# A change to a kernel

A Trainium2 kernel in raw Bass. Each change is traced through the code before it is run; then its result is given, and at the end why.

## The inputs

From the reference program:

~~~python
D_MODEL = 1024
BATCH = 1
SEQ = 128
DEPTH = 2
DEC_BATCH = 1
DEC_SEQ = 512
PAST_LEN = 128
GRID_W = 64
Q_BLOCK = 128
ROPE_BASE = 10000.0
NORM_EPS = 1e-6
HA = 4
DA = 64
HB = 4
NOPE = 64
ROPE_B = 32
VB = 128
Q_LORA = 192
KV_LORA = 128
HC = 8
NC = 64
W_LORA = 64
A_LORA = 64
G_LORA = 128
WKV_LN_EPS = 64e-5
WKV_DECAY_SCALE = 0.606531
HD = 8
PD = 64
G_SSM = 2
NS = 64
CHUNK = 128
D_INNER = HD * PD
CONV_CH = D_INNER + 2 * G_SSM * NS
F_FF = 2816
A_COLS = 3 * HA * 2 * DA
B_COLS = Q_LORA + KV_LORA + ROPE_B
C_COLS = 3 * HC * NC + 2 * W_LORA + 2 * A_LORA + G_LORA
D_COLS = D_INNER + CONV_CH + HD
MIX_WIDTH = HA * 2 * DA + HB * VB
kernel_name = 'hybrid_diffusion_trunk_step'
~~~

The reference program's inputs, by name, type and shape:

~~~text
x_prompt: float32 [1, 128, 1024]
x_sample: float32 [1, 512, 1024]
cache_l0_k: float32 [1, 4, 128, 128]
cache_l0_v: float32 [1, 4, 128, 128]
cache_l0_ckv: float32 [1, 128, 128]
cache_l0_kpe: float32 [1, 128, 32]
state_l1_wkv_fwd: float32 [1, 8, 64, 64]
state_l1_wkv_bwd: float32 [1, 8, 64, 64]
state_l1_ssm_fwd: float32 [1, 8, 64, 64]
state_l1_ssm_bwd: float32 [1, 8, 64, 64]
c: float32 [1, 1024]
c_ctx: float32 [1024]
ada_w_0: float32 [1024, 6144]
ada_b_0: float32 [6144]
norm1_0: float32 [1024]
norm2_0: float32 [1024]
ffn_up_0: float32 [1024, 5632]
ffn_conv_w_0: float32 [3, 5632]
ffn_conv_b_0: float32 [5632]
ffn_down_0: float32 [2816, 1024]
l0_w_in: float32 [1024, 1888]
l0_lambda_q1: float32 [64]
l0_lambda_k1: float32 [64]
l0_lambda_q2: float32 [64]
l0_lambda_k2: float32 [64]
l0_subln: float32 [128]
l0_q_norm: float32 [192]
l0_w_uq: float32 [192, 384]
l0_kv_norm: float32 [128]
l0_w_ukv: float32 [128, 768]
l0_w_out: float32 [1024, 1024]
ada_w_1: float32 [1024, 6144]
ada_b_1: float32 [6144]
norm1_1: float32 [1024]
norm2_1: float32 [1024]
ffn_up_1: float32 [1024, 5632]
ffn_conv_w_1: float32 [3, 5632]
ffn_conv_b_1: float32 [5632]
ffn_down_1: float32 [2816, 1024]
l1_w_in: float32 [1024, 3208]
l1_mu: float32 [1920]
l1_w0: float32 [2, 512]
l1_w2: float32 [2, 64, 512]
l1_a0: float32 [2, 512]
l1_a2: float32 [2, 64, 512]
l1_g2: float32 [128, 512]
l1_k_k: float32 [512]
l1_k_a: float32 [512]
l1_r_k: float32 [8, 64]
l1_ln_w: float32 [512]
l1_ln_b: float32 [512]
l1_conv_w: float32 [3, 768]
l1_conv_b: float32 [768]
l1_A_log: float32 [2, 8]
l1_dt_bias: float32 [2, 8]
l1_D: float32 [2, 8]
l1_gnorm: float32 [512]
l1_w_out: float32 [1024, 1024]
norm_f: float32 [1024]
~~~

## The kernel

This version passes the check below. Parts that the changes do not touch are left out, as marked.

~~~python
import math
from contextlib import ExitStack
import numpy as np
import concourse.bass as bass
from concourse import mybir
F32 = mybir.dt.float32
F32R = mybir.dt.float32r
ALU = mybir.AluOpType
ACT = mybir.ActivationFunctionType
AXX = mybir.AxisListType.X
P = 128
D = 1024
# ... lines 13 to 21 left out
QK = NOPE + ROPE
# ... lines 23 to 25 left out
DEC = 0.606531
EPS = 1e-6
ADA_FIRST = 4
RING = 2
BATCH = (24 - ADA_FIRST) // 2
COND0 = 2 * (BATCH - 1)
SLOT = 4096
# ... lines 33 to 35 left out
def param_columns():
    at, n = {}, 0
    for name, w in ([("cond", 2 * KT)] +
# ... lines 39 to 44 left out
        at[name] = n
        n += w
    return at, n
def const_columns():
    at, n = {}, 0
    for name, w in (("ident", P), ("blk", P), ("rotA", P), ("rotB", P), ("cosA", NL), ("sinA", NL),
                    ("cosB", NL), ("sinB", NL), ("gmask", 2 * P), ("wmask", 2 * P), ("wlev", 12 * 64),
                    ("id64", 64), ("reset65", 650), ("reset", NT), ("sel6", 6 * P), ("rmask", 8)):
        at[name] = (n, w)
        n += w
    return at, n
def build(nc, t_in, t_out):
    PC, NPAR = param_columns()
    CC, NCON = const_columns()
    ctx = ExitStack()
    with ctx:
        def sb(name, n, dt=F32):
            return ctx.enter_context(nc.sbuf_tensor(name, [P, n], dt))
        def sem(name):
            return ctx.enter_context(nc.semaphore(name))
        ps_all = ctx.enter_context(nc.psum_tensor("ps", [P, 8 * 512], F32))
        def bank(b, n=512, p0=0, p1=P):
            return ps_all[p0:p1, 512 * b:512 * b + n]
# ... lines 68 to 71 left out
        def rounded(name, over, at, n):
            return nc.alloc_sbuf_tensor_at(name, [P, n], F32R, offset=place[over] + 4 * at)
# ... lines 74 to 111 left out
        def plan():
            def ada(l, b):
                blocks.append(("ada", kblock(t_in[f"ada_w_{l}"], 512 * b, 512 * b + 512)))
            for l in range(2):
# ... lines 116 to 118 left out
                win = t_in[f"l{l}_w_in"]
# ... lines 120 to 126 left out
                for b in range(2):
                    blocks.append(("wout", kblock(t_in[f"l{l}_w_out"], 512 * b, 512 * b + 512)))
                up, down = t_in[f"ffn_up_{l}"], t_in[f"ffn_down_{l}"]
# ... lines 130 to 150 left out
        S = {}
        def sg(name):
            if name not in S:
                S[name] = sem(name)
            return S[name]
# ... lines 156 to 169 left out
        def mm(pe, out, lhsT, rhs, first=True, last=True):
            return pe.matmul(out, lhsT, rhs, start=first, stop=last)
        def project(pe, pair, lhs, rhs, nk, p1=P, toks=SEG, p0=0, before=None):
            for k in range(nk):
                if before is not None:
                    before(k)
                for a, b in toks:
                    ins = mm(pe, ps_all[p0:p1, 1024 * pair + a:1024 * pair + b], lhs(k), rhs(k, a, b),
                             k == 0, k == nk - 1)
            return ins
        def pair_ap(pair, a=0, b=NT, p0=0, p1=P):
            return ps_all[p0:p1, 1024 * pair + a:1024 * pair + b]
        CUT = 3 * P
        EARLY, LATE = ((0, CUT),), ((CUT, NT),)
        def spair(pair, a=0, b=NT, p0=0, p1=P, cut=NT // 2):
            o = 1024 * pair + 512 - cut
            return ps_all[p0:p1, o + a:o + b]
        def project_split(pe, pair, wh, wl, xh, xl, nk, before=None, p1=P, toks=HALF, cut=NT // 2):
# ... lines 188 to 257 left out
        def root(i, heads):
            return small[:, 110 + 10 * (i % 2):110 + 10 * (i % 2) + NCH * heads]
        def token_sums(pe, pair, squares, col, first, last):
            heads = col.shape[1]
            for c in range(NCH):
                ins = pe.matmul(ps_all[:, 1024 * pair + heads * c:1024 * pair + heads * c + heads], squares[:, P * c:P * c + P], col,
                                start=first and c == 0, stop=last, skip_group_check=True)
            return ins
        spread_rows = lambda half: stat[:, NT * half:NT * half + NT] if half < 2 else sqb[:, 0:NT]
        def spread(dve, i, half, heads):
            to = spread_rows(half).rearrange("p (c e x) -> p c e x", c=NCH, e=heads)
            r = root(i, heads).rearrange("p (c e) -> p c e", c=NCH)
            return dve.tensor_copy(to, r.unsqueeze(3).to_broadcast([P, NCH, heads, P // heads]))
        def turn_back(pe, pair, half):
            for c in range(NCH):
                ins = pe.transpose(ps_all[:, 1024 * pair + P * c:1024 * pair + P * c + P],
# ... lines 274 to 281 left out
        def norm_act(act, shift):
# ... lines 283 to 285 left out
            act.activation(root(0, 1), bank(6, NCH), ACT.Sqrt, bias=small[:, 16:17], scale=1.0 / D)\
# ... lines 287 to 345 left out
        def part_sum(pe, s, p):
            a, b = PARTS[p]
            for i, m in enumerate((6, 7)):
# ... lines 349 to 353 left out
                for c in range(a // P, b // P):
                    ins = pe.matmul(bank(6 + p)[:, c - a // P:c - a // P + 1], tile(sqb, i)[:, P * c:P * c + P], ones[:, 0:1],
                                    start=i == 0 and c == a // P, stop=i == 1, skip_group_check=True)
# ... lines 357 to 363 left out
        def part_root(act, s, p):
            a, b = PARTS[p]
            act.wait_ge(sg("norm_sum"), part_sem(s, p))
            act.activation(small[:, 110 + a // P:110 + b // P], bank(6 + p, (b - a) // P), ACT.Sqrt, bias=small[:, 16:17],
                           scale=1.0 / D).then_inc(sg("norm_root"), 1)
# ... lines 369 to 420 left out
        def out_w_lo(dve, b, part):
# ... lines 422 to 425 left out
            at = SLOT * (n % RING) + w * part
            dve.tensor_tensor(wl_b[:, at:at + w], ring[:, at:at + w],
                              wh_b[:, SLOT * b + w * part:SLOT * b + w * part + w].bitcast(F32), ALU.subtract)\
                .then_inc(sg("w_lo"), 1)
        def wout0_pe(pe):
            s, units = 0, res_units(0)
            v = lambda buf, at: buf[:, at:at + SLOT].rearrange("p (k c) -> p k c", k=KT)
# ... lines 433 to 573 left out
        def w_lo_dve(dve, l, f, part, parts):
# ... lines 575 to 578 left out
            at = SLOT * (n % RING) + w * part
            dve.tensor_tensor(wl_b[:, at:at + w], ring[:, at:at + w],
# ... lines 581 to 645 left out
        def ffn_act(act, l, shift):
            for m in range(FT):
                for half in range(2):
# ... lines 649 to 652 left out
                    act.activation(tile(cacc, 2 * (m % 2) + half), spair(n % 3, cut=up_cut(n)), ACT.Identity,
                                   bias=pc(f"ffn_b{l}", half * FT + m), scale=cw(l, 1, half * FT + m))\
# ... lines 655 to 757 left out
        def m0_w_hi(act, j, part):
# ... lines 759 to 765 left out
            at = SLOT * (i % RING) + w * part
            act.activation(m0_hi[j][:, w * part:w * part + w], ring[:, at:at + w], ACT.Copy).then_inc(sg("in_hi"), 1)
        def m0_w_lo(dve, j, part):
            w = m0_w(j) // 4
            dve.wait_ge(sg("in_hi"), 4 * (j - 1) + part + 1)
            at = SLOT * (m0_block[j] % RING) + w * part
            dve.tensor_tensor(wl_b[:, at:at + w], ring[:, at:at + w], m0_hi[j][:, w * part:w * part + w].bitcast(F32),
# ... lines 773 to 858 left out
        def mix0_act(act):
# ... lines 860 to 863 left out
            for m in range(8):
                act.wait_ge(sg("m0_prod"), n + 1)
                psum = lambda a, b: pair_ap(n % 3, a, b) if m < 4 else spair(n % 3, a, b)
                if m < 4:
                    act.activation(q(m), psum(0, NT), ACT.Copy, scale=DA ** -0.5).then_inc(sg("m0_copied"), 1)
# ... lines 869 to 902 left out
            def low_root(k):
                _, mat, scale, eps, _ = low_norms[2][k]
                act.wait_ge(sg("st_sum"), 2 + k)
                act.activation(root(k, 1), bank(6, NCH), ACT.Sqrt, bias=small[:, eps:eps + 1], scale=scale).then_inc(sg("st_root"), 1)
            squares(0)
            for tt in range(5):
# ... lines 909 to 917 left out
                elif tt == 3:
                    act.wait_ge(sg("lam_sum"), 1)
                    act.activation(small[:, 28:30], bank(5, 2), ACT.Exp).then_inc(sg("lam_exp"), 1)
# ... lines 921 to 1061 left out
        def att_act(act, g):
# ... lines 1063 to 1065 left out
            def exps(u, s):
# ... lines 1067 to 1075 left out
                act.activation(pb, pair_ap(i % 2, 0, w), ACT.Exp, bias=small[:, c:c + 1],
                               accum_out=small[:, c + 4:c + 5]).then_inc(sg(x + "exp"), 1)
            def out(hd):
                act.wait_ge(sg(x + "values"), latent_at(hd))
                act.activation(merged(4 * g + hd, 0, NL), bank(6), ACT.Copy).then_inc(sg(x + "out"), 1)
# ... lines 1081 to 1219 left out
        def up0_query_act(act, hd):
            act.wait_ge(sg("u0_prod"), hd + 1)
            act.activation(q_b[0:QK, NT * hd:NT * hd + NT], pair_ap(hd % 2, 0, NT, 0, QK), ACT.Copy,
                           scale=QK ** -0.5).then_inc(sg("u0_copied"), 1)
# ... lines 1224 to 1263 left out
        def up0_act(act):
# ... lines 1265 to 1269 left out
            act.activation(sub_rows, pair_ap(3), ACT.Sqrt, bias=small[:, 16:17], scale=1.0 / P).then_inc(sg("head_root"), 1)
# ... lines 1271 to 1313 left out
        def in_rounded(q):
            if q == 0:
                at = SLOT * (in_block[0] % RING) + SLOT // 2
                return wl_b[:, at:at + in_w(0)]
# ... lines 1318 to 1324 left out
        def in_lo(dve, q):
            i, w = in_block[q], in_w(q)
            dve.wait_ge(sg("in_hi"), 12 + q + 1)
            at = SLOT * (i % RING)
            dve.tensor_tensor(wl_b[:, at:at + w], ring[:, at:at + w], in_rounded(q).bitcast(F32),
# ... lines 1330 to 1334 left out
        def mix1_pe(pe):
            n = 0
            for q, cols in enumerate(IN_COLS):
# ... lines 1338 to 1356 left out
                for m in range(cols):
# ... lines 1358 to 1371 left out
                    for j in KK_AT.get(n - 2, ()):
                        pe.wait_ge(sg("head_sq"), 4 + j + 1)
                        for k in range(NCH):
                            ins = pe.matmul(bank(6)[:, 10 * j + 2 * k:10 * j + 2 * k + 2], tile(sqb, j % 2)[:, P * k:P * k + P], blk2,
                                            start=j == 0 and k == 0, stop=True, skip_group_check=True)
# ... lines 1377 to 1389 left out
        def first_bend(act, i):
            act.wait_ge(sg("wkv_lora"), i + 1)
            half = lambda b: bank(b, 320).rearrange("p (c t) -> p c t", c=5)
            act.activation(sw65[:, 5 * i:5 * i + 5, 1:65], half(6), ACT.Tanh, bias=hb_b[:, 0:1], scale=0.5)\
                .then_inc(sg("low_ready"), 1)
            act.activation(c10(agx_b)[:, 5 * i:5 * i + 5, :], half(7), ACT.Tanh, bias=hb_b[:, 8:9], scale=0.5)\
# ... lines 1396 to 1421 left out
        def softplus_act(act):
            act.wait_ge(sg("sp_abs"), 1)
            act.activation(spa[0:104, :], spa[0:104, :], ACT.Exp, scale=-1.0).then_inc(sg("dt_steps"), 1)
# ... lines 1425 to 1427 left out
        def mix1_act(act):
            act.activation(small[0:56, EXPA:EXPA + 1], pc("A_log", 0, 1, 0, 56), ACT.Exp).then_inc(sg("dt_steps"), 1)
            act.wait_ge(sg("mu_ready"), 1)
            for n in range(26):
# ... lines 1432 to 1440 left out
                act.activation(tile(buf, t), spair(n % 3), ACT.Identity, bias=b, scale=w1).then_inc(sg("p1_centre"), 1)
# ... lines 1442 to 1450 left out
                for j in KK_AT.get(n, ()):
# ... lines 1452 to 1455 left out
                    act.activation(tile(sqb, j % 2), k_(j), ACT.Square, scale=pc("k_k", j)).then_inc(sg("head_sq"), 1)
# ... lines 1457 to 1492 left out
        def mix1_dve(dve, ch):
# ... lines 1494 to 1500 left out
            for at, name in ((0, "w0"), (8, "a0")):
                ch(dve.tensor_scalar(hb_b[:, at:at + 8], pc(name, 0, 8), 0.5, None, ALU.mult))
# ... lines 1503 to 1538 left out
        btok, tokD, de_b = tk(5 * P), tk(5 * 40), tk(16)
# ... lines 1540 to 1544 left out
        sst = tk(2 * 256)
# ... lines 1546 to 1548 left out
        M_b, _, er_b, ct_b = tk(2 * 1024), tk(2 * 512), tk(2 * 512), tk(2 * 512)
# ... lines 1550 to 1553 left out
        er = lambda u: er_b[:, 512 * (u % 3):512 * (u % 3) + 512] if u % 3 < 2 else work[:, 2048:2560]
        xde_b = work[:, SSD0:SSD0 + 2 * 512]
        xtok = merged_b[:, 0:5 * 512]
# ... lines 1557 to 1571 left out
        def ssd_prep_dve(dve, ch):
            for c, (_, mixed, second) in enumerate(PREP_BANKS):
                dve.wait_ge(sg("ssd_tok"), c + 1)
                dve.tensor_copy(gram_b[:, c, 0, :], bank(mixed)[:, 256:384])
                dve.tensor_copy(gram_b[:, c, 1, :], bank(second, P)).then_inc(sg("ssd_grcp"), 1)
                for t in PREP_SKIP[c]:
                    dve.tensor_scalar(merged(4 + t), tile(xs_b, t), small[:, DSUM + t:DSUM + t + 1], None, ALU.mult)\
                        .then_inc(sg("ssd_skip"), 1)
            dve.wait_ge(sg("ssd_grcp"), 5)
            dve.wait_ge(sg("p1_silu"), 10)
        def ssd_prep_act(act):
            for c, (tokens, mixed, _) in enumerate(PREP_BANKS):
                act.wait_ge(sg("ssd_tok"), c + 1)
                act.activation(xtok[:, 512 * c:512 * c + 512], bank(tokens), ACT.Copy)
                act.wait_ge(sg("ssd_grcp"), c + 1)
                act.activation(btok[:, P * c:P * c + P], bank(mixed)[:, 0:P], ACT.Copy)
                act.activation(tokD[:, 40 * c:40 * c + 40], bank(mixed)[:, P:P + 40], ACT.Copy).then_inc(sg("ssd_tokcp"), 1)
                if c == 0:
                    act.activation(de_b[:, 0:1], ones[:, 0:1], ACT.Exp)
        def ssd_prep_pe(pe):
            pe.wait_ge(sg("dq_ready"), 1)
            pe.wait_ge(sg("dt_steps"), 4)
            pe.wait_ge(sg("p1_silu"), 10)
            first_lora(pe, 1)
            for c, (tokens, mixed, second) in enumerate(PREP_BANKS):
                if c == 0:
                    pe.wait_ge(sg("p1_done"), 25)
                elif c == 1:
                    pe.wait_ge(sg("low_ready"), 5)
                else:
                    pe.wait_ge(sg("ssd_tokcp"), c - 1)
                    if c == 2:
                        pe.wait_ge(sg("p1_done"), 26)
                for t in range(4):
                    pe.transpose(bank(tokens)[:, P * t:P * t + P], tile(xs_b, t, P * c, P * c + P), ident[:, :])
                pe.transpose(bank(mixed)[:, 0:P], bc_b[:, P * c:P * c + P], ident[:, :])
                mm(pe, bank(mixed)[:, P:P + 40], dq_b[0:104, P * c:P * c + P], dt_turn)
                for g in range(2):
                    p0 = 64 * g
                    ins = mm(pe, bank(mixed)[:, 256:384] if g == 0 else bank(second, P),
                             bc_b[p0:p0 + 64, P * c:P * c + P], bc_b[p0:p0 + 64, NT + P * c:NT + P * c + P])
                ins.then_inc(sg("ssd_tok"), 1)
            pe.wait_ge(sg("ssd_never"), 1)
        def ssd_pe(pe):
            def decays(u):
                d, c = UNITS[u]
                pe.wait_ge(sg("ssd_rows"), EXP_ORDER.index(c) + 1)
                if u >= 2:
                    pe.wait_ge(sg("ssd_exp"), u - 1)
                else:
                    pe.wait_ge(sg("ssd_tokcp"), 4)
                for half in range(2):
                    to = bank(2 * (u % 2) + half)
                    pe.matmul(to, ident_r[:, :], never_r[:, 512 * d:512 * d + 512], start=True, stop=False, skip_group_check=True)
                    ins = pe.matmul(to, sel_r[:, P * (3 * d + half):P * (3 * d + half) + P], exp_r[c][:, :],
                                    start=False, stop=True, skip_group_check=True)
                ins.then_inc(sg("ssd_seg"), 1)
            def rows(u):
                d, c = UNITS[u]
                if u == 0:
                    pe.wait_ge(sg("ssd_tokcp"), 5)
                else:
                    pe.wait_ge(sg("ssd_er"), u)
                mm(pe, bank(4), sel_r[:, P * (3 * d + 2):P * (3 * d + 3)], exp_r[c][:, :]).then_inc(sg("ssd_acum"), 1)
            def back(u):
                d, c = UNITS[u]
# ... lines 1638 to 1662 stand in the diff
            rows(0)
            decays(1)
            for u in range(10):
                if u + 1 < 10:
                    rows(u + 1)
                if u + 2 < 10:
                    decays(u + 2)
                back(u)
        def ssd_act(act):
            for u in range(10):
                d, c = UNITS[u]
                x = u % 2
                end = P - 1 if d == 0 else 0
                M3 = M_b[:, 1024 * x:1024 * x + 1024].rearrange("p (h t) -> p h t", t=P)
                act.wait_ge(sg("ssd_acum"), u + 1)
                if u >= 3:
                    act.wait_ge(sg("ssd_state"), u - 2)
                    act.wait_ge(sg("ssd_ct"), u - 2)
                act.activation(er(u), bank(4), ACT.Exp).then_inc(sg("ssd_er"), 1)
                act.wait_ge(sg("ssd_seg"), u + 1)
                if u >= 2:
                    act.wait_ge(sg("ssd_y"), u - 1)
                    act.wait_ge(sg("ssd_xde"), u - 1)
                for hd in range(8):
                    ins = act.activation(M3[:, hd, :], ps_all[:, 1024 * x + P * hd:1024 * x + P * hd + P], ACT.Exp,
                                         bias=tokD[:, 40 * c + 32 * d + hd:40 * c + 32 * d + hd + 1])
# ... lines 1689 to 1701 stand in the diff
                d, c = UNITS[u]
                x = u % 2
                pool.wait_ge(sg("ssd_er"), u + 1)
                by_r = lambda b: b.rearrange("p (r t) -> p r t", t=P)
                pool.tensor_tensor(by_r(ct_b[:, 512 * x:512 * x + 512]), by_r(er(u)), bc_b[:, NT + P * c:NT + P * c + P].unsqueeze(1).to_broadcast([P, 4, P]),
                                   ALU.mult).then_inc(sg("ssd_ct"), 1)
                pool.wait_ge(sg("ssd_ct"), u + 1)
                pool.wait_ge(sg("ssd_de"), u + 1)
                if u >= 2:
                    pool.wait_ge(sg("ssd_s"), u - 1)
# ... lines 1712 to 1721 stand in the diff
                dve.wait_ge(sg("ssd_de"), u + 1)
                M = M_b[:, 1024 * (u % 2):1024 * (u % 2) + 1024].rearrange("p (g r t) -> p g r t", g=2, r=4)
                dve.tensor_tensor(M, M, gram_b[:, c, :, :].unsqueeze(2).to_broadcast([P, 2, 4, P]), ALU.mult).then_inc(sg("ssd_m"), 1)
            def back(u):
                d, c = UNITS[u]
                x = u % 2
                end = P - 1 if d == 0 else 0
                if u == 0:
# ... lines 1730 to 1736 stand in the diff
                    dve.wait_ge(sg("ssd_yread"), u + 1)
                    dve.tensor_tensor(od, od, zg_b[:, :].rearrange("p (f n) -> p f n", n=NT)[:, :, P * c:P * c + P], ALU.mult)
                dve.wait_ge(sg("ssd_s"), u + 1)
                if u in (6, 7):
                    dve.memset(sst[:, 256 * d:256 * d + 256], 0.0).then_inc(sg("ssd_state"), 1)
                    return
# ... lines 1743 to 1749 stand in the diff
                if u < 10:
# ... lines 1751 to 1757 stand in the diff
                        .then_inc(sg("wkv_scan"), 1)
                if u == 7:
                    dve.wait_ge(sg("wkv_scan"), 1)
                    r = small[:, KK_ROOT:KK_ROOT + 10].rearrange("p (c e) -> p c e", c=NCH)
                    dve.tensor_copy(spread_of(0).rearrange("p (c e x) -> p c e x", c=NCH, e=2),
                                    r.unsqueeze(3).to_broadcast([P, NCH, 2, 64])).then_inc(sg("wkv_spread"), 1)
            dve.wait_ge(sg("ssd_state"), 10)
        NC, CL, JOBS = NT // 64, 64, 8
        GSZ = NC * 2 * 192
        tk = area(0)
        AR_b, BK_b = tk(2 * (64 + 2 * NT)), tk(3 * NT)
        UV_b, sf_b = tk(4 * NT), tk(512)
        assert 2688 + 3 * NT + 4 * NT + 512 >= W0 + 4 * NT
        c_reset2, c_wmask, c_wlev, c_id64 = tk(650), tk(2 * P), tk(12 * 64), tk(64)
        assert 2688 + 3 * NT + 4 * NT + 512 + 650 + 2 * P + 13 * 64 <= W0 + 8 * NT
        pv_b, _ = tk(36), tk(24)
        RH_b, X_b, XT_b = tk(4 * NT), tk(2 * NT), tk(2 * NT)
        cum_b, swx_b = tk(650), tk(650)
        V_b, W_b, RP_b, PH_b, ZP_b = tk(NT), tk(NT), tk(NT), tk(NT), tk(NT)
        assert 2688 + 3 * NT + 8 * NT + 9 * NT + 3 * 650 + 572 + 2 * P + 13 * 64 <= CB
        assert 2688 + 3 * NT + 8 * NT + 8 * NT + 3 * 650 + 572 + 2 * P + 13 * 64 <= SSD_C + NT + 6 * P + 8 + 512 + 2 * P
        SCAN_STORED = 16 * 5
        s0_b = ring[:, 2 * GSZ:2 * GSZ + 512]
        assert 2 * GSZ + 512 <= RING * SLOT
        en_b, agx_b, km_b = stat[:, 0:650], sqb[:, 0:NT], sqb[:, NT:2 * NT]
        c10 = lambda ap: ap.rearrange("p (c t) -> p c t", c=NC)
        AR = lambda n: AR_b[:, 1344 * (n % 2) + 64:1344 * (n % 2) + 1344].rearrange("p (c x t) -> p c x t", c=NC, x=2)
        BK = BK_b[:, :].rearrange("p (c x t) -> p c x t", c=NC, x=3)
        G_ = lambda n: ring[:, GSZ * (n % 2):GSZ * (n % 2) + GSZ].rearrange("p (c e x) -> p c e x", c=NC, e=2)
        two = lambda buf, n: buf[:, 2 * NT * (n % 2):2 * NT * (n % 2) + 2 * NT].rearrange("p (c e x) -> p c e x", c=NC, e=2)
        UV, RH = lambda n: two(UV_b, n), lambda n: two(RH_b, n)
        one = lambda buf, n: c10(buf[:, NT * (n % 2):NT * (n % 2) + NT])
        X_, XT_ = lambda n: one(X_b, n), lambda n: one(XT_b, n)
        V_, W_, RP_, PH_, ZP_ = c10(V_b), c10(W_b), c10(RP_b), c10(PH_b), c10(ZP_b)
        en65, ep65, sw65 = c10(en_b), c10(cum_b), c10(swx_b)
        wlev = lambda d, lev: c_wlev[:, 384 * d + 64 * lev:384 * d + 64 * lev + 64]
        HALF5, THIRD = ((0, 5), (5, 10)), ((0, 4), (4, 8), (8, 10))
        ROWS = ((0, 64), (64, P))
        pv = lambda n, c, w=1: pv_b[:, 12 * (n % 3) + c:12 * (n % 3) + c + w]
        def chain_steps(d):
            lat, ctx = (list(range(8)), [8, 9]) if d == 0 else (list(range(7, -1, -1)), [9, 8])
            moves = [(a, b) for a, b in zip(lat, lat[1:])]
            return [moves[0], (ctx[0], ctx[1]), moves[1], (ctx[1], None)] + moves[2:], lat[0], ctx[0]
        BESIDE = (
            (("lora", 1, 0), ("uw", -1, 0), ("uw", -1, 1)), (("lora", 1, 1),), (), (("uw", -1, 2), ("scan", 1, 0)),
            (("phi", -1, 0), ("phi", -1, 1), ("z", -1, 0)), (("phi", -1, 2), ("start", -1, 0), ("z", -1, 1)),
            (("chain", -1, 0), ("prod", 1, 0), ("yi", -1, 0), ("prod", 1, 1), ("yi", -1, 1), ("chain", -1, 1)),
            (("prod", 1, 2), ("vt", 1, 0)),
            (("prod", 1, 3), ("prod", 1, 4)), (("chain", -1, 2), ("vt", 1, 1)), (("atok", 1, 0),),
            (("vt", 1, 2), ("gram", 1, 0), ("chain", -1, 3)), (("gram", 1, 1),), (("chain", -1, 4),),
            (("gram", 1, 2), ("chain", -1, 5)), (("atok", 1, 1), ("lkv", 1, 0), ("chain", -1, 6)),
            (("bktok", 1, 0), ("lkv", 1, 1)), (("chain", -1, 7), ("bktok", 1, 1)), (("x0", 1, 0), ("chain", -1, 8)),
            (("x0", 1, 1), ("ye", -1, 0), ("ye", -1, 1)))
        TURNED = (0, "scan", 1, 2, 3)
        ONCE = {1: (("sums", 0, 0),), 4: (("spread", 1, 0),), 6: (("turn", 1, 0),), 7: (("turn", 1, 1), ("spread", 2, 0)),
                9: (("turn", 2, 0), ("turn", 2, 1), ("spread", 3, 0)), 11: (("turn", 3, 0), ("turn", 3, 1), ("spread", 4, 0)),
                13: (("turn", 4, 0), ("turn", 4, 1))}
        def wkv_first():
            return [("turn", 0, 0), ("turn", 0, 1)] + [("vt", 0, i) for i in range(3)] + [("squares", 0, 0)] + \
                [("prod", 0, i) for i in range(5)] + \
                [("gram", 0, i) for i in range(3)] + [("bktok", 0, 0), ("bktok", 0, 1)] + \
                [("atok", 0, 0), ("atok", 0, 1), ("lkv", 0, 0), ("lkv", 0, 1), ("x0", 0, 0), ("x0", 0, 1)]
        def wkv_last(n):
            return [("uw", n, q) for q in range(3)] + [("phi", n, q) for q in range(3)] + \
                [("start", n, 0), ("z", n, 0), ("z", n, 1)] + \
# ... lines 1823 to 1859 left out
        def wkv_pe(pe):
            for kind, n, i in wkv_order():
                j, d = n // 2, n % 2
                if kind == "sums":
                    to = claim(pe, kind, n, i)
                    pe.wait_ge(sg("head_sq"), 4 + 4 + 1)
                    for t in range(4):
                        for c in range(NCH):
                            ins = pe.matmul(bank(to)[:, c:c + 1], square_of(t)[:, P * c:P * c + P], ones[:, 0:1],
                                            start=t == 0 and c == 0, stop=t == 3, skip_group_check=True)
# ... lines 1870 to 1901 left out
                elif kind == "vt":
                    to = claim(pe, kind, n, i)
                    for w in range(4 * i, min(4 * i + 4, 11)):
                        at = (8 + j) * NT + 64 * (w - 1)
                        ins = pe.transpose(bank(to)[:, P * (w - 4 * i):P * (w - 4 * i) + P], work[:, CB + at:CB + at + P], ident[:, :])
                    ins.then_inc(sg("wkv_vt"), 1)
                elif kind == "atok":
# ... lines 1909 to 1912 left out
                    for c in range(c0, c1):
                        for e in range(2):
                            p0, p1 = ROWS[e]
                            at = 1344 * (n % 2) + 64 + P * c - 64 * e
                            ins = pe.transpose(bank(banks[e])[:, 64 * (c - c0):64 * (c - c0) + 64], AR_b[p0:p1, at:at + P],
# ... lines 1918 to 2033 left out
        def wkv_act(act):
            act.wait_ge(sg("wkv_half"), 1)
            for kind, n, i in wkv_order():
# ... lines 2037 to 2043 left out
                elif kind == "sums":
                    act.wait_ge(sg("head_sum"), 1 + 4 + 1)
                    done(act.activation(root(0, 1), bank(bank_of(kind, n, i), NCH), ACT.Sqrt, bias=small[:, 16:17], scale=1.0 / 512))
                elif kind == "lora":
                    act.wait_ge(sg("wkv_lora"), 2 * n + i + 1)
                    done(act.activation(sw65[:, 5 * i:5 * i + 5, 1:65], half(), ACT.Tanh,
                                        bias=hb_b[:, 4 * d + j:4 * d + j + 1], scale=0.5))
                    done(act.activation(c10(agx_b)[:, 5 * i:5 * i + 5, :], half(1), ACT.Tanh,
                                        bias=hb_b[:, 8 + 4 * d + j:9 + 4 * d + j], scale=0.5), 1)
                elif kind == "scan":
                    act.wait_ge(sg("wkv_scan"), n + 1)
                    act.activation(en_b[:, :], cum_b[:, :], ACT.Exp, scale=-0.5 * DEC)
                    act.activation(cum_b[:, :], cum_b[:, :], ACT.Exp, scale=0.5 * DEC).then_inc(sg("wkv_exp"), 1)
# ... lines 2057 to 2094 left out
        def wkv_dve(dve, ch):
# ... lines 2096 to 2098 left out
            for at in (0, 1344):
                ch(dve.memset(AR_b[:, at:at + 64], 0.0))
            dve.wait_ge(sg("wkv_loaded"), 16 * 4)
            many = lambda ap, k: ap.unsqueeze(1).to_broadcast([P, k, ap.shape[1]])
            links = 0
            for kind, n, i in wkv_order():
# ... lines 2105 to 2108 left out
                if kind == "spread":
# ... lines 2110 to 2114 left out
                    else:
                        at = KK_ROOT + 10 * TURNED[n]
                        r = small[:, at:at + 10].rearrange("p (c e) -> p c e", c=NCH)
# ... lines 2118 to 2132 left out
                elif kind == "scan":
                    dve.wait_ge(sg("wkv_sw"), 2 * n + 2)
                    dve.tensor_tensor_scan(cum_b[:, :], c_reset2[:, :], swx_b[:, :], 0.0, ALU.mult, ALU.add)\
                        .then_inc(sg("wkv_scan"), 1)
                elif kind == "prod":
# ... lines 2138 to 2147 left out
                    elif i == 1:
                        dve.wait_ge(sg("wkv_ag"), n + 1)
                        dve.wait_ge(sg("wkv_exp"), n + 1)
# ... lines 2151 to 2163 left out
                elif kind == "gram":
                    dve.wait_ge(sg("wkv_gram"), 3 * n + i + 1)
                    c0, c1 = THIRD[i]
                    for e in range(2):
                        done(dve.tensor_tensor(G_(n)[:, c0:c1, e, 0:128], psum(128, c1 - c0, e),
                                               many(c_wmask[:, P * d:P * d + P], c1 - c0), ALU.mult), e)
                elif kind == "v":
                    lev, g = i
                    dve.wait_ge(sg("wkv_v"), 10 * n + 2 * (lev - 1) + g + 1)
                    dve.tensor_tensor(V_[:, 5 * g:5 * g + 5, :], VX(g), many(wlev(d, lev), 5), ALU.mult).then_inc(sg("wkv_vm"), 1)
# ... lines 2174 to 2182 left out
                elif kind == "phi":
# ... lines 2184 to 2187 left out
                    done(dve.tensor_tensor(PH_[:, c0:c1, :], p[:, :, 64:128], many(c_id64[:, :], c1 - c0), ALU.add))
# ... lines 2189 to 2196 left out
                elif kind == "start":
                    dve.wait_ge(sg("wkv_phi"), 3 * n + 3)
                    dve.tensor_scalar(W_[:, chain_steps(d)[1], :], s0_b[:, P * j + 64 * d:P * j + 64 * d + 64],
# ... lines 2200 to 2229 left out
        def wkv_pool(pool):
            pl = Chain(pool, "pool_chain")
            pl.n = 1
            pool.wait_ge(sg("wkv_loaded"), 16 * 4)
            for kind, n, i in wkv_order():
# ... lines 2235 to 2247 left out
                elif kind == "gram" and i == 2:
                    pool.wait_ge(*evacuated("gram", n, 2, 1))
                    for e in range(2):
                        p0, p1 = ROWS[e]
                        pl(pool.tensor_tensor(XT_(n)[p0:p1], G_(n)[p0:p1, :, e, 0:64],
                                              wlev(d, 0)[p0:p1].unsqueeze(1).to_broadcast([64, NC, 64]), ALU.mult))
                    pool.tensor_tensor(XT_(n), XT_(n), c_id64[:, :].unsqueeze(1).to_broadcast([P, NC, 64]), ALU.add)\
# ... lines 2255 to 2325 left out
        def post_act(act):
# ... lines 2327 to 2331 left out
            for j in range(4):
# ... lines 2333 to 2338 left out
                act.activation(root(st0[j], 2), bank(6, NCH * 2), ACT.Sqrt, bias=small[:, 18:19], scale=1.0 / 64)\
# ... lines 2340 to 2448 left out
            mix0_dve(dve, ch)
            leave_phase(dve, DVE_)
            att_dve(dve, 0, ch)
            up0_dve(dve, ch)
            att_dve(dve, 1, ch)
            dve.wait_ge(sg("ada_taken"), ADA_FIRST + 2)
            for l, i in ((0, 1), (1, 0), (1, 1)):
                ada_gain(dve, l, i, ch)
            wout_dve(dve, 0, lambda t, c: mod(0, 2, t, c), g_eff(1), lambda t, c: mod(0, 3, t, c), ch)
            ffn_dve(dve, 0, g_eff(2), lambda t, c: mod(1, 0, t, c), ch)
            leave_phase(dve, DVE_)
            part_spread(dve, 1, 1, ch)
            part_tiles(dve, 1, 1, g_eff(2), lambda t, c: mod(1, 0, t, c))
            mix1_dve(dve, ch)
            ssd_prep_dve(dve, ch)
            ssd_dve(dve, ch)
            leave_phase(dve, DVE_)
            wkv_dve(dve, ch)
            leave_phase(dve, DVE_)
            post_dve(dve, ch)
            dve.wait_ge(sg("stored"), SCAN_STORED + 16)
            wout_dve(dve, 2, lambda t, c: mod(1, 2, t, c), g_eff(3), lambda t, c: mod(1, 3, t, c), ch)
            ffn_dve(dve, 1, lambda t, c: pc("norm_f", t), None, ch)
            part_spread(dve, 3, 1, ch)
            part_tiles(dve, 3, 1, lambda t, c: pc("norm_f", t), None)
        outs = [0]
        @block.gpsimd
        def _(pool):
            con = t_in["const"]
            cs = lambda name, p0=0, p1=P: con[p0:p1, CC[name][0]:CC[name][0] + CC[name][1]]
            def store(dst, src):
                pool.dma_start(dst, src).then_inc(sg("stored"), 16)
                outs[0] += 1
            pool.dma_start(par[:, :], t_in["params"]).then_inc(sg("par_loaded"), 16)
            pool.dma_start(ident[:, :], cs("ident")).then_inc(sg("x_loaded"), 16)
            pool.dma_start(h_b[:, :].rearrange("p (t n) -> p t n", n=NT), t_in["xT"].rearrange("(t p) n -> p t n", p=P))\
                .then_inc(sg("x_loaded"), 16)
            pool.wait_ge(sg("ada_rows"), ADA_FIRST)
            for dst, src in ((blk[:, :], cs("blk")), (cosA, cs("cosA")), (sinA, cs("sinA")), (cosB, cs("cosB")), (sinB, cs("sinB")), (rotA, cs("rotA")), (rotB, cs("rotB")),
                             (wuq[:, 0:384], t_in["l0_w_uq"][0:P, :]), (wuq[0:64, 384:768], t_in["l0_w_uq"][P:QL, :]),
                             (wukv, t_in["l0_w_ukv"]),
                             (v_b[:, 2048:2560].rearrange("p (h d) -> p h d", h=4), t_in["cv"].rearrange("h t d -> t h d")),
                             (ckv_b[:, NL:NT], t_in["cckvT"]), (kpe_b[64:QK, NL:NT], t_in["ckpeT"])):
                pool.dma_start(dst, src).then_inc(sg("m0_loaded"), 16)
            pool.dma_start(k_b[:, :].rearrange("p (h n) -> p h n", h=4)[:, :, NL:NT], t_in["ckT"].rearrange("h d t -> d h t"))\
                .then_inc(sg("m0_loaded"), 16)
            pool.dma_start(rt_b[:, 0:P], cs("ident")).then_inc(sg("m0_loaded"), 16)
            pool.dma_start(rt_b[:, P:2 * P], cs("ident")).then_inc(sg("m0_loaded"), 16)
            leave_phase(pool, POOL_)
            store(t_out["k"].rearrange("h d t -> d h t"), k_b[:, :].rearrange("p (h n) -> p h n", h=4)[:, :, KP0:NK])
            store(t_out["v"], v_b[:, 2560:3072])
            store(t_out["ckv"], ckv_b[:, KP0:NK])
            store(t_out["kpe"], kpe_b[64:QK, KP0:NK])
            pool.wait_ge(sg("stored"), 16 * outs[0])
            up0_pool(pool)
            leave_phase(pool, POOL_)
            for dst, src in ((c_reset, cs("reset")), (c_sel, cs("sel6")), (c_rmask, cs("rmask")), (c_gm, cs("gmask")),
                             (sst, t_in["ssm0"])):
                pool.dma_start(dst, src).then_inc(sg("ssd_loaded"), 16)
            for dst, src in ((w2s, t_in["l1_w2"].rearrange("i r n -> (i r) n")), (a2s, t_in["l1_a2"].rearrange("i r n -> (i r) n")),
                             (g2s, t_in["l1_g2"])):
# ... lines 2510 to 2517 stand in the diff
            wkv_pool(pool)
            leave_phase(pool, POOL_)
            store(t_out["wkv"], sf_b)
            pool.wait_ge(sg("stored"), 16 * outs[0])
            for p, (a, b) in enumerate(PARTS):
                for t in range(0, KT, 4):
                    pool.wait_ge(sg("norm_scaled"), part_count(3, p, t + 3))
                    store(t_out["yT"][P * t:P * t + 4 * P, a:b].rearrange("(t p) n -> p t n", p=P),
                          hn_b[:, NT * t:NT * t + 4 * NT].rearrange("p (t n) -> p t n", n=NT)[:, :, a:b])
# ... lines 2527 to 2536 stand in the diff
                for src, kt, c0, width, row in parts:
                    dst = ring[:, (n % RING) * SLOT:(n % RING) * SLOT + kt * row].rearrange("p (k c) -> p k c", k=kt)
                    sp.dma_start(dst[:, :, c0:c0 + width], src).then_inc(full[n % RING], 16)
def pack_columns(v):
    return np.ascontiguousarray(np.asarray(v).reshape(-1, P).T)
def shape_constants():
    at, n = const_columns()
    out = np.zeros((P, n), np.float32)
    def put(name, a):
        c, w = at[name]
        a = np.asarray(a, np.float32)
        out[:a.shape[0], c:c + w] = a.reshape(a.shape[0], w)
    i = np.arange(P)
    put("ident", np.eye(P))
    put("blk", (i[:, None] // 64 == i[None, :] // 64))
    pos = np.arange(NL)
    row, col = (pos // 64).astype(np.float32), (pos % 64).astype(np.float32)
    def tables(dim, reps, offset):
        quarter = dim // 4
        inv = (np.float32(10000.0) ** (-np.arange(quarter, dtype=np.float32) / np.float32(quarter))).astype(np.float32)
        cos, sin = np.zeros((P, NL), np.float32), np.zeros((P, NL), np.float32)
        rot = np.zeros((P, P), np.float32)
        for r in range(reps):
            for part, ps in enumerate((row, col)):
                for m in range(quarter):
                    ang = (ps * inv[m]).astype(np.float32)
                    a = offset + r * dim + part * 2 * quarter + m
                    b = a + quarter
                    cos[a] = cos[b] = np.cos(ang)
                    sin[a], sin[b] = -np.sin(ang), np.sin(ang)
                    rot[b, a] = rot[a, b] = 1.0
        return cos, sin, rot
    for x, args in (("A", (DA, 2, 0)), ("B", (ROPE, 1, NOPE))):
        cos, sin, rot = tables(*args)
        put("cos" + x, cos), put("sin" + x, sin), put("rot" + x, rot)
    s, t = i[:, None], i[None, :]
    put("gmask", np.stack([t >= s, t <= s], 1))
    s, t = i[:, None] % 64, np.arange(64)[None, :]
    put("wmask", np.concatenate([t > s, t >= s, t < s, t <= s], 1))
    lev = []
    for d in range(2):
        for b in range(6):
            w = 1 << b
            same = (s // (2 * w)) == (t // (2 * w))
            lower = same & (s % (2 * w) >= w) & (t % (2 * w) < w)
            upper = same & (s % (2 * w) < w) & (t % (2 * w) >= w)
            lev.append(lower if (d == 0) != (b == 0) else upper)
    put("wlev", np.concatenate(lev, 1))
    put("id64", s == t)
    put("reset65", np.tile((np.arange(650) % 65 != 0)[None], (P, 1)))
    put("reset", np.tile((np.arange(NT) % P != 0)[None], (P, 1)))
    sel6, rmask = np.zeros((P, 6, P)), np.zeros((P, 8))
    for d, base in enumerate((0, 32)):
        for part in range(3):
            for hd in range(8):
                row = base + 8 * part + hd
                sel6[row, 3 * d + hd // 4] = 1
                sel6[row, 3 * d + 2, 64 * (hd // 4):64 * (hd // 4) + 64] = 1
                rmask[row, hd % 4] = 1
                rmask[row, 4], rmask[row, 5] = -(part >= 1), -(part >= 2)
# ... lines 2597 to 2599 left out
def lay_out(inp):
    f = {k: np.asarray(v) for k, v in inp.items()}
    at, n = param_columns()
    par = np.zeros((P, n), np.float32)
    def put(name, cols):
        par[:, at[name]:at[name] + cols.shape[1]] = cols
# ... lines 2606 to 2636 left out
    arrays = {
        "params": par, "const": shape_constants(),
# ... lines 2639 to 2641 left out
        "ssm0": ssm, "wkv0": wkv,
# ... lines 2643 to 2652 left out
def kernel(**inputs):
# ... lines 2654 to 2657 left out
    t_in = {k: nc.dram_tensor("in_" + k, v.shape, mybir.dt.from_np(v.dtype), kind="ExternalInput").ap()
            for k, v in arrays.items()}
    t_out = {k: nc.dram_tensor("out_" + k, s, F32, kind="ExternalOutput").ap() for k, s in OUTS.items()}
    build(nc, t_in, t_out)
# ... lines 2662 to 2670 left out
~~~

## The check

Each version is built for the chip and then run in the instruction-level simulator with its race detector on. The run must end, and the outputs must be finite and agree with the reference within bounds. A version can fail by a data race, a semaphore race, a deadlock, NaN or inf, wrong values, a read of memory that it has not written, or a refusal by the build. The simulator fills memory that was never written with NaN and refuses most reads of bytes that still belong to an earlier tile. The race detector takes semaphore waits and drains, with what follows from them, as order. Queue order serves between TensorE's matmuls and transposes, except in the row-tile case below; on another engine it does not order a compute instruction's write after an earlier compute instruction's read, whatever the distance. It also counts as data races, when nothing orders them, two engines on one PSUM bank and 32-partition quadrant, reads included; two matmuls from different row tiles of one tiling mode into one bank and quadrant; and two Pool instructions in which different Q7 cores both read or both write the same 16 partitions, the cores being counted from each operand's start partition. A wait on an engine's compute instruction covers its earlier compute instructions. Most reads of SBUF or PSUM bytes last written under another tensor's name are refused, padding included.

## Change 1, to the kernel above

~~~diff
--- before.py
+++ after.py
@@ -1638,25 +1638,24 @@
                 x = u % 2
                 pe.wait_ge(sg("ssd_ct"), u + 1)
                 pe.wait_ge(sg("ssd_m"), u + 1)
-                if u >= 1:
-                    pe.wait_ge(sg("ssd_yread"), u)
                 if u >= 2:
+                    pe.wait_ge(sg("ssd_yread"), u - 1)
                     pe.wait_ge(sg("ssd_state"), u - 1)
-                out = lambda hd: bank(5 + hd // 4)[64 * (hd % 2):64 * (hd % 2) + 64, P * (hd % 4 // 2):P * (hd % 4 // 2) + P]
-                for heads in ((0, 1, 4, 5), (2, 3, 6, 7)):
-                    for hd in heads:
-                        mm(pe, out(hd), xtok[:, 512 * c + 64 * hd:512 * c + 64 * hd + 64],
-                           M_b[:, 1024 * x + P * hd:1024 * x + P * hd + P], True, False)
-                    for hd in heads:
-                        g, r = hd // 4, hd % 4
-                        ins = mm(pe, out(hd), sst[64 * g:64 * g + 64, 256 * d + 64 * r:256 * d + 64 * r + 64],
-                                 ct_b[64 * g:64 * g + 64, 512 * x + P * r:512 * x + P * r + P], False, True)
+                def out(hd):
+                    at = 256 * x + P * (hd % 4 // 2)
+                    return bank(5 + hd // 4)[64 * (hd % 2):64 * (hd % 2) + 64, at:at + P]
+                for hd in (0, 1, 4, 5, 2, 3, 6, 7):
+                    pe.matmul(out(hd), xtok[:, 512 * c + 64 * hd:512 * c + 64 * hd + 64],
+                              M_b[:, 1024 * x + P * hd:1024 * x + P * hd + P], start=hd % 4 < 2, stop=False, skip_group_check=True)
+                for hd in (0, 1, 4, 5, 2, 3, 6, 7):
+                    g, r = hd // 4, hd % 4
+                    ins = pe.matmul(out(hd), sst[64 * g:64 * g + 64, 256 * d + 64 * r:256 * d + 64 * r + 64],
+                                    ct_b[64 * g:64 * g + 64, 512 * x + P * r:512 * x + P * r + P],
+                                    start=False, stop=True, skip_group_check=True)
                 ins.then_inc(sg("ssd_y"), 1)
                 pe.wait_ge(sg("ssd_xde"), u + 1)
-                if u >= 1:
-                    pe.wait_ge(sg("ssd_state"), u)
                 for g in range(2):
-                    ins = mm(pe, bank(7)[64 * g:64 * g + 64, 0:256], btok[:, P * c + 64 * g:P * c + 64 * g + 64],
+                    ins = mm(pe, bank(7)[64 * g:64 * g + 64, 256 * x:256 * x + 256], btok[:, P * c + 64 * g:P * c + 64 * g + 64],
                              xde_b[:, 512 * x + 256 * g:512 * x + 256 * g + 256])
                 ins.then_inc(sg("ssd_s"), 1)
             decays(0)
@@ -1689,13 +1688,12 @@
                 ins.then_inc(sg("ssd_exp"), 1)
                 act.wait_ge(sg("ssd_exp"), u + 1)
                 act.activation(de_b[:, 8 * x:8 * x + 8], M3[:, :, end], ACT.Copy).then_inc(sg("ssd_de"), 1)
-                if u == 7:
-                    act.wait_ge(sg("wkv_scan"), 1)
-                    act.activation(en_b[:, :], cum_b[:, :], ACT.Exp, scale=-0.5 * DEC)
-                    act.activation(cum_b[:, :], cum_b[:, :], ACT.Exp, scale=0.5 * DEC).then_inc(sg("wkv_exp"), 1)
+            act.wait_ge(sg("wkv_scan"), 1)
+            act.activation(en_b[:, :], cum_b[:, :], ACT.Exp, scale=-0.5 * DEC)
+            act.activation(cum_b[:, :], cum_b[:, :], ACT.Exp, scale=0.5 * DEC).then_inc(sg("wkv_exp"), 1)
             act.wait_ge(sg("p1_done"), 26)
             act.activation(low(2), low(2), ACT.Tanh, scale=0.5).then_inc(sg("low_ready"), 1)
-        def ssd_pool(pool, loads):
+        def ssd_pool(pool):
             by_head = lambda b, o: b[:, o:o + 512].rearrange("p (h t) -> p h t", t=64)
             pool.wait_ge(sg("ssd_tokcp"), 5)
             for u in range(10):
@@ -1712,10 +1710,6 @@
                 pool.tensor_tensor(by_head(xde_b, 512 * x), by_head(xtok, 512 * c),
                                    de_b[:, 8 * x:8 * x + 8].unsqueeze(2).to_broadcast([P, 8, 64]), ALU.mult).then_inc(sg("ssd_xde"), 1)
                 pool.wait_ge(sg("ssd_xde"), u + 1)
-                if 1 <= u <= len(loads):
-                    pool.wait_ge(sg("ssd_tok"), 5)
-                    pool.wait_ge(sg("ssd_skip"), 4)
-                    pool.dma_start(*loads[u - 1]).then_inc(sg("reset_loaded" if u == 1 else "wkv_loaded"), 16)
         def ssd_dve(dve, ch):
             def weigh(u):
                 d, c = UNITS[u]
@@ -1730,7 +1724,7 @@
                     dve.wait_ge(sg("ssd_skip"), 4)
                 dve.wait_ge(sg("ssd_y"), u + 1)
                 y4 = merged_b[:, 4 * NT:8 * NT].rearrange("p (g t n) -> p g t n", g=2, n=NT)[:, :, :, P * c:P * c + P]
-                yp = ps_all[:, 512 * 5:512 * 7].rearrange("p (g t n) -> p g t n", g=2, n=P)[:, :, 0:2, :]
+                yp = ps_all[:, 512 * 5:512 * 7].rearrange("p (g t n) -> p g t n", g=2, n=P)[:, :, 2 * x:2 * x + 2, :]
                 dve.tensor_tensor(y4, y4, yp, ALU.add).then_inc(sg("ssd_yread"), 1)
                 if UNITS.index((1 - d, c)) < u:
                     od = merged_b[:, 4 * NT:8 * NT].rearrange("p (f n) -> p f n", n=NT)[:, :, P * c:P * c + P]
@@ -1743,7 +1737,7 @@
                 S3 = sst[:, 256 * d:256 * d + 256].rearrange("p (r t) -> p r t", t=64)
                 er3 = er(u).rearrange("p (r t) -> p r t", t=P)
                 for r in range(4):
-                    ins = dve.scalar_tensor_tensor(S3[:, r, :], S3[:, r, :], er3[:, r, end:end + 1], bank(7, 256)[:, 64 * r:64 * r + 64],
+                    ins = dve.scalar_tensor_tensor(S3[:, r, :], S3[:, r, :], er3[:, r, end:end + 1], bank(7)[:, 256 * x + 64 * r:256 * x + 64 * r + 64],
                                                    ALU.mult, ALU.add)
                 ins.then_inc(sg("ssd_state"), 1)
             for u in range(11):
@@ -1751,7 +1745,7 @@
                     weigh(u)
                 if u >= 1:
                     back(u - 1)
-                if u == 5:
+                if u == 9:
                     dve.wait_ge(sg("reset_loaded"), 16)
                     dve.wait_ge(sg("wkv_sw"), 2)
                     dve.tensor_tensor_scan(cum_b[:, :], c_reset2[:, :], swx_b[:, :], 0.0, ALU.mult, ALU.add)\
@@ -2510,8 +2504,7 @@
                 pool.dma_start(dst, src).then_inc(sg("lora_loaded"), 16)
             pool.wait_ge(sg("lora_loaded"), 48)
             first_sum_pool(pool, Chain(pool, "pool_chain"))
-            ssd_pool(pool, ((c_reset2, cs("reset65")), (c_wmask, cs("wmask")), (c_wlev, cs("wlev")), (c_id64, cs("id64")),
-                            (s0_b, t_in["wkv0"])))
+            ssd_pool(pool)
             leave_phase(pool, POOL_)
             store(t_out["ssm"], sst)
             assert SCAN_STORED == 16 * outs[0]
@@ -2527,10 +2520,17 @@
             pool.wait_ge(sg("stored"), 16 * outs[0])
         WKV_LEFT = 4
         first_after_wkv = max(n for n, b in enumerate(blocks) if b[0] == "win") + 1
+        part_of_const = lambda name: t_in["const"][:, CC[name][0]:CC[name][0] + CC[name][1]]
         @block.sync
         def _(sp):
             for n, (_, parts) in enumerate(blocks):
                 if n == first_after_wkv:
+                    sp.wait_ge(sg("ssd_tok"), 5)
+                    sp.wait_ge(sg("ssd_skip"), 4)
+                    sp.dma_start(c_reset2, part_of_const("reset65")).then_inc(sg("reset_loaded"), 16)
+                    for name, to in (("wmask", c_wmask), ("wlev", c_wlev), ("id64", c_id64)):
+                        sp.dma_start(to, part_of_const(name)).then_inc(sg("wkv_loaded"), 16)
+                    sp.dma_start(s0_b, t_in["wkv0"]).then_inc(sg("wkv_loaded"), 16)
                     sp.wait_ge(phase, 4 * WKV_LEFT)
                 if n >= RING:
                     sp.wait_ge(*released[n - RING])
~~~

### Trace

1. The hunks in diff order.
 - PE `back(u)`: the `ssd_yread` and `ssd_state` waits are loosened. Banks 5, 6 and 7 are split into 256-column halves by `x = u % 2`, and the matmul order and start flags change.
 - ACT `ssd_act`: the scan exponentials move from u == 7 to after the loop.
 - Pool: `ssd_pool` loses its `loads` and their DMAs.
 - DVE `back(u)`: `yp` and the bank 7 operand take the x half.
 - DVE loop: the scan moves from u == 5 to u == 9.
 - Pool call site: the load list goes.
 - SP: the five loads are issued before `first_after_wkv`, behind `ssd_tok` 5 and `ssd_skip` 4.

2. Indices of the new halves. For head hd, `at = 256 * x + P * (hd % 4 // 2)`, in bank 5 + hd//4, rows 64*(hd%2). For x=0 the columns are 0 and 128, and for x=1 they are 256 and 384. The DVE view has four t blocks of 128 per bank and takes `2 * x:2 * x + 2`, so blocks 0,1 or 2,3. These are the same columns. Bank 7 has `256 * x` on both sides. Indexing closes.

3. Start flags. `start=hd % 4 < 2` holds for hd 0, 1, 4, 5. Heads 0 and 1 clear bank 5 on rows 0-63 and 64-127, and heads 4 and 5 do the same in bank 6. The question is whether a clear harms a group. The Trainium skill (PSUM page) says that `first_mm` clears bits, not data, over the whole bank in the quadrants written. The other half holds finished sums, which keep their data. Heads 2, 3, 6, 7 then find clear bits in their columns and overwrite, and the second loop with start=False adds. All clears come before all adds. The arithmetic closes.

4. Row tiles. The second loop uses rows 64g of `sst`. Group g=0 goes to bank 5 and g=1 to bank 6, so two row tiles never share a bank. The K=128 matmuls use the full array. The bank 7 pair has K=128 and differs in column rows 64g. No conflict arises between TensorE writes.

5. PE against DVE on banks 5 and 6, for the first trips. DVE runs u=0: `weigh(0)`, then u=1: `weigh(1)`, then `back(0)`. `weigh(1)` raises `ssd_m` to 2 before `back(0)` reads anything. PE `back(0)` ends its y matmuls with `ssd_y` = 1. PE `back(1)` then waits `ssd_ct` >= 2, `ssd_m` >= 2 and nothing else, because `if u >= 2:` now guards both other waits. It writes banks 5 and 6, columns 256-511. Meanwhile DVE `back(0)`, let through by `ssd_y` >= 1, executes `dve.tensor_tensor(y4, y4, yp, ALU.add)`, reading banks 5 and 6, columns 0-255, all four quadrants.

6. Does any indirect wait put the DVE read of unit 0 before the PE writes of unit 1? `ssd_ct` 2 comes from Pool unit 1, which follows `ssd_er` 2 and Pool's unit 0. Pool unit 0 needs `ssd_de` 1. ACT's er(1) needs `ssd_acum` 2, and its state wait begins at u >= 3. PE `rows(1)` needs `ssd_er` 1, and `decays(2)` needs `ssd_exp` 1. None of these depends on `ssd_yread` 1 or `ssd_state` 1. `ssd_m` 2 precedes the read in DVE's program. The pair is unordered. The old `pe.wait_ge(sg("ssd_yread"), u)` was that order.

7. Are different columns an excuse? The PSUM page states that a different address in the same bank and quadrant still collides, and the check counts two engines on one bank and quadrant. The columns differ but the banks and quadrants do not, so this is a bank conflict.

8. Middle and last trips. At u=5 PE waits `ssd_yread` 4, covering units 0..3, while DVE may be reading unit 4. At u=9 it waits 8 while unit 8 may be being read. The same gap stands each trip.

9. Bank 7. PE writes unit u after `ssd_xde` u+1. Pool reaches that with `ssd_s` u-1 and `ssd_de` u+1. The removed `ssd_state` u wait was what ordered DVE's `scalar_tensor_tensor` reads of unit u-1. Those reads of the other half now meet the writes with no order, so bank 7 has the same fault, also from u=1.

10. Same-half reuse. Unit u reuses the half of u-2, and `ssd_yread` u-1 and `ssd_state` u-1 cover unit u-2. That part closes. Whether `sst` is current for direction d depends on the order of `UNITS`, which is left out.

11. The scan. It now stands under `if u == 9:` with `.then_inc(sg("wkv_scan"), 1)`. The unchanged code below has `if u == 7: dve.wait_ge(sg("wkv_scan"), 1)` on the same engine. Before the change the scan at u=5 fed it. Now DVE at u=7 waits for an increment that DVE itself issues at u=9. The other printed increment is in `wkv_dve`, later still. After `back(6)`, DVE stops for ever, and PE, ACT and Pool stall behind it. This hang is also certain, but only at u=7.

12. SP loads. `ssd_tok` 5 and `ssd_skip` 4 are the conditions Pool used. They come from PE and DVE before the unit loop, and the SP wait needs nothing from later ring blocks. `reset_loaded` 16 for the scan is then satisfiable. Which tensors lay under `c_wmask` and its neighbours before is in left-out lines. ACT's exponentials after the loop follow `wkv_scan` 1 and would be fine if it came.

13. Ranking. Two faults are certain: the bank 5/6 conflict (and bank 7 with it) from unit 1, and the self-wait of DVE at u=7. The conflict concerns instructions executed six units earlier, and raw code gives the build no printed cycle check that would find the hang beforehand. The race is therefore expected to be met first, with the hang as the nearest alternative.

Verdict before the run: it fails with a data race (chance of passing: 1 in 100).

### Result

The version failed with a data race.

~~~text
PsumBankConflict: PSUM bank conflict (core 0): PE WRITE(ps) and the earlier DVE READ(ps) both use PSUM bank 5, partitions 0-31, and nothing orders them: the earlier instruction is DVE instruction #967 and engine PE is only synchronized with DVE instructions through #966.
Prior Instruction I-19592 : DVE TensorTensor wait:S[ssd_y]>=1 out=[dt.float32@merged_set+2560:[[5120, 128], [640, 4], [1, 128]]] in=[dt.float32@merged_set+2560:[[5120, 128], [640, 4], [1, 128]], dt.float32@ps_set+2560:[[4096, 128], [512, 2], [1, 256]]] op=AluOpType.add  update:S[ssd_yread]++1
Current Instruction I-6771 :  PE Matmult wait:S[ssd_m]>=2 out=[dt.float32@ps_set+2816:[[4096, 64], [1, 128]]] in=[dt.float32@work_set+1024:[[30528, 128], [1, 128]], dt.float32@merged_set+1536:[[5120, 128], [1, 64]]] start_tensor_calc=True stop_tensor_calc=False tile_size=(128, 64) tile_position=(0, 0) 
~~~

## Trying a fix

Step 5 found it: PE I-6771, unit 1, `ps_set+2816`, after `ssd_m` >= 2 (#966), meets DVE I-19592 (#967) reading bank 5. The two loosened PE waits must return, bank 7's per step 9; for step 11's self-wait, the spread must follow the scan to u == 9.

~~~diff
--- before.py
+++ after.py
@@ -1639,6 +1639,7 @@
                 pe.wait_ge(sg("ssd_ct"), u + 1)
                 pe.wait_ge(sg("ssd_m"), u + 1)
+                if u >= 1:
+                    pe.wait_ge(sg("ssd_yread"), u)
                 if u >= 2:
-                    pe.wait_ge(sg("ssd_yread"), u - 1)
                     pe.wait_ge(sg("ssd_state"), u - 1)
                 def out(hd):
@@ -1655,4 +1656,6 @@
                 ins.then_inc(sg("ssd_y"), 1)
                 pe.wait_ge(sg("ssd_xde"), u + 1)
+                if u >= 1:
+                    pe.wait_ge(sg("ssd_state"), u)
                 for g in range(2):
                     ins = mm(pe, bank(7)[64 * g:64 * g + 64, 256 * x:256 * x + 256], btok[:, P * c + 64 * g:P * c + 64 * g + 64],
@@ -1751,5 +1754,5 @@
                     dve.tensor_tensor_scan(cum_b[:, :], c_reset2[:, :], swx_b[:, :], 0.0, ALU.mult, ALU.add)\
                         .then_inc(sg("wkv_scan"), 1)
-                if u == 7:
+                if u == 9:
                     dve.wait_ge(sg("wkv_scan"), 1)
                     r = small[:, KK_ROOT:KK_ROOT + 10].rearrange("p (c e) -> p c e", c=NCH)
~~~

`ssd_yread` u and `ssd_state` u put each DVE read of banks 5, 6 and 7 before the next unit's PE writes. At u == 9 the spread waits for a scan just issued; its consumers likely all stand in the next phase. The remaining risk is the SP loads: they may now start before Pool's first units, and what else lies under `c_wmask` or `s0_b` is not printed. That weighs moderately. Chance of passing: 77 in 100.

The patched version passed the check.

The run confirms the patch as a whole: with both waits back, the check is clean while the column halves stay. It is a cure (not run on a chip). It gives up the overlap that the halves were meant to allow: PE again waits for DVE's read of the previous unit. The move of the spread to u == 9 was not tested alone, and the run does not show the hang itself. No other printed place needs mending. One remark of the try is too broad: what lies under `s0_b` is printed, since `s0_b = ring[:, 2 * GSZ:2 * GSZ + 512]` puts it in the block ring. When the last weight block there is released rests on left-out lines.

## Why change 1 failed

The deciding rule is in the Trainium skill's PSUM page: two engines conflict per bank and quadrant, not per address. Before the change, `pe.wait_ge(sg("ssd_yread"), u)` protected banks 5 and 6, and the `ssd_state` >= u wait protected bank 7.

A chip would be harmed if the two accesses overlapped: that page measures a collision error and mostly wrong data for the reader, even at disjoint columns. This version on a chip: not run.

The trace in hindsight. The forecast was right, by the right cause. Steps 5 to 7 decided it. One detail of step 4 is false: the K=128 matmuls do not use the full array, since the message shows `tile_size=(128, 64)`, all 128 rows but 64 columns. They still span every row, so the step's conclusion about row tiles is unaffected.

The result settles that the bank conflict comes first. Step 9's bank 7 conflict and step 11's hang were not reached. Both follow from the code, and the patched version removes both; no run tested either by itself.

Steps 10 and 12 left `UNITS` and the buffers under `c_wmask` open. The patched version keeps the SP loads, and the check found no fault in them.

To carry over. When a PSUM buffer is doubled by splitting a bank into column halves and the writer's wait for the reader is loosened by one trip, check bank and quadrant, not columns. The read of the other half must still be ordered against every TensorE write into the same bank and quadrant.
